# A change to a kernel

A Trainium2 kernel in Tile. Each change is traced through the code before it is run; then its result is given, and at the end why.

## The inputs

From the reference program:

~~~python
D_MODEL = 1024
BATCH = 1
SEQ = 2048
DEPTH = 1
CHUNK = 64
D_MIX = D_MODEL
D_A = D_MIX // 2
D_B = D_MIX - D_A
A_HEADS = 4
A_BLOCK = 128
A_HEAD_DIM = D_A // A_HEADS
B_HEADS = 4
B_DK = D_B // 2
B_DV = D_B
B_HEAD_K = B_DK // B_HEADS
B_HEAD_V = B_DV // B_HEADS
B_GATE_RANK = 16
B_GATE_TAU = 16.0
D_FF = 4 * D_MODEL
D_IN = 2 * D_A + 2 * B_DK + 2 * B_DV + B_GATE_RANK
EPS = 1e-6
kernel_name = "hybrid_gmlp_gla_sqrelu_sandwich"
_drawn_inputs = setup_inputs
def setup_inputs(seed: int = 0) -> dict:
    key = jax.random.key(seed)
    ks = jax.random.split(key, 20)
    n = jax.random.normal
    def gain(k, d):
        return 1.0 + 0.05 * n(k, (DEPTH, d), jnp.float32)
    return {
        "x": n(ks[0], (BATCH, SEQ, D_MODEL), jnp.float32),
        "pre_mix_g": gain(ks[1], D_MODEL),
        "w_in": n(ks[2], (DEPTH, D_MODEL, D_IN), jnp.float32) * D_MODEL ** -0.5,
        "gmlp_ln_g": gain(ks[3], D_A),
        "gmlp_ln_b": 0.02 * n(ks[4], (DEPTH, D_A), jnp.float32),
        "gmlp_ws": n(ks[5], (DEPTH, A_HEADS, A_BLOCK, A_BLOCK), jnp.float32) * A_BLOCK ** -0.5,
        "gmlp_bs": 1.0 + 0.1 * n(ks[6], (DEPTH, A_HEADS, A_BLOCK), jnp.float32),
        "gmlp_out_g": gain(ks[7], D_A),
        "gla_gate_w": n(ks[8], (DEPTH, B_GATE_RANK, B_DK), jnp.float32) * B_GATE_RANK ** -0.5,
        "gla_gate_b": 0.5 * n(ks[9], (DEPTH, B_DK), jnp.float32),
        "gla_out_g": gain(ks[10], B_DV),
        "w_out": n(ks[11], (DEPTH, D_MIX, D_MODEL), jnp.float32) * D_MIX ** -0.5,
        "post_mix_g": gain(ks[12], D_MODEL),
        "pre_ff_g": gain(ks[13], D_MODEL),
        "w_ff1": n(ks[14], (DEPTH, D_MODEL, D_FF), jnp.float32) * D_MODEL ** -0.5,
        "w_ff2": n(ks[15], (DEPTH, D_FF, D_MODEL), jnp.float32) * D_FF ** -0.5,
        "post_ff_g": gain(ks[16], D_MODEL),
    }
def setup_inputs(seed=0):
    import zlib
    import numpy as np
    out = dict(_drawn_inputs(seed))
    spreads = {}
    factors = {'gmlp_ln_g': 10.357,
     'gmlp_ln_b': 25.083,
     'gla_out_g': 2.869,
     'gmlp_bs': 3.854,
     'gmlp_out_g': 2.971}
    for name, (base, spread) in spreads.items():
        noise = np.random.default_rng([zlib.crc32(name.encode()), seed]).standard_normal(out[name].shape)
        drawn = base * np.exp(spread * noise) if base else spread * noise
        out[name] = __import__('jax').numpy.asarray(drawn.astype(out[name].dtype))
    for name, factor in factors.items():
        out[name] = (out[name] * factor).astype(out[name].dtype)
    return out
~~~

## The kernel

This version passes the check below.

~~~python
from contextlib import ExitStack
import numpy as np
import concourse.bass as bass
import concourse.tile as tile
from concourse import mybir
from concourse._compat import with_exitstack
F32 = mybir.dt.float32
F32R = mybir.dt.float32r
U32 = mybir.dt.uint32
AF = mybir.ActivationFunctionType
ALU = mybir.AluOpType
PSUM = bass.MemoryType.PSUM
DRAM = bass.MemoryType.DRAM
P = 128
D = 1024
S = 2048
KT = D // P
DFF = 4 * D
EPS = 1e-6
TB = 512
NB = S // TB
TPB = TB // P
NT = S // P
HALF = 1024
NH = S // HALF
TPH = HALF // P
FG = 4
NBIG = 40
NW = 6
NG = DFF // (P * FG)
GROUPS = {
    "vb": [(1536, 512)],
    "q": [(1024, 256), (2560, 16)],
    "k": [(1280, 256)],
    "g": [(2048, 512)],
    "v": [(512, 512)],
    "u": [(0, 512)],
}
def run_together(main, jobs, width=2, rate=1):
    active = []
    turn = 0
    for todo in main:
        for _ in range(rate if todo is None else todo):
            while len(active) < width and jobs:
                active.append(jobs.pop(0)())
            if not active:
                break
            turn %= len(active)
            if next(active[turn], "end") == "end":
                active.pop(turn)
            else:
                turn += 1
@with_exitstack
def trunk(
    ctx: ExitStack, tc, x, xt, pre_mix_g, w_in, ln_g, ln_b, wst, bst, out_g, gate_w, gate_b,
    w_out, post_mix_g, pre_ff_g, w1, w2, post_ff_g, tri, sel, mask, ident_in, out,
):
    nc = tc.nc
    v, a, pe, pool, dma = nc.vector, nc.scalar, nc.tensor, nc.gpsimd, nc.sync
    ctx.enter_context(tc.manual_schedule(engines={mybir.EngineType.PE}))
    cst = ctx.enter_context(tc.tile_pool(name="cst", bufs=1))
    big = ctx.enter_context(tc.tile_pool(name="big", bufs=NBIG))
    dram = ctx.enter_context(tc.tile_pool(name="dram", bufs=1, space=DRAM))
    ps = ctx.enter_context(tc.tile_pool(name="ps", bufs=4, space=PSUM))
    outp = ctx.enter_context(ExitStack())
    wp = outp.enter_context(tc.tile_pool(name="wp", bufs=1, reuse_waits="tile"))
    mixp = ctx.enter_context(ExitStack())
    mix = mixp.enter_context(tc.tile_pool(name="mix", bufs=1, side="right", reuse_waits="tile"))
    h_d = [dram.tile([P, D], F32, name=f"h_d{i}") for i in range(NT)]
    ht_d = [dram.tile([P, KT, TB], F32, name=f"ht_d{b}") for b in range(NB)]
    mhalf = cst.tile([P, 4], F32, name="mhalf")
    v.memset(mhalf, -0.5)
    gpre = cst.tile([P, KT], F32, name="gpre")
    dma.dma_start(gpre, pre_mix_g)
    ident = cst.tile([P, P], F32, name="ident")
    outg = cst.tile([P, KT], F32, name="outg")
    fgt = cst.tile([P, KT], F32, name="fgt")
    def slot(name, dt=F32):
        return big.tile([P, 512], dt, name=name, tag="big")
    def split_lo(out_lo, src, hi):
        v.tensor_tensor(out_lo, src, hi.bitcast(F32), ALU.subtract)
    def mm3(ps, ahi, alo, bhi, blo, start, stop):
        pe.matmul(ps, ahi, blo, start=start, stop=False)
        pe.matmul(ps, ahi, bhi, start=False, stop=False)
        pe.matmul(ps, alo, bhi, start=False, stop=stop)
    def bank(name, tag="mx"):
        return ps.tile([P, 512], F32, name=name, tag=tag)
    def rsqrt(small, ss, n, scale, name):
        r = small.tile([P, n], F32, name=f"rs_{name}", tag="rs", bufs=6)
        v.tensor_scalar(r, ss, scale, EPS, ALU.mult, ALU.add)
        pool.tensor_tensor(r, r, mhalf[:, :n], ALU.pow)
        return r
    lng = mix.tile([P, 512], F32, name="lng")
    lnb = mix.tile([P, 512], F32, name="lnb")
    gw = mix.tile([16, 256], F32, name="gw")
    gb = mix.tile([P, 256], F32, name="gb")
    wt = mix.tile([P, 512], F32, name="wt")
    bs = mix.tile([P, 4], F32, name="bs")
    msk = mix.tile([P, P], U32, name="msk")
    trif = mix.tile([P, 260], F32, name="trif")
    trir = mix.tile([P, 260], F32R, name="trir")
    stm = [mix.tile([P, 512], F32, name=f"stm{i}") for i in range(2)]
    qtm = [mix.tile([P, 512], F32, name=f"qtm{i}") for i in range(2)]
    pg = wp.tile([P, D], F32, name="pg")
    def consts():
        dma.dma_start(ident, ident_in)
        dma.dma_start(gw, gate_w)
        dma.dma_start(gb, gate_b.partition_broadcast(P))
        dma.dma_start(msk, mask)
        dma.dma_start(trif[:, 0:256], tri)
        dma.dma_start(trif[:, 256:258], sel)
        dma.dma_start(lng, ln_g.partition_broadcast(P))
        dma.dma_start(lnb, ln_b.partition_broadcast(P))
        dma.dma_start(wt, wst)
        dma.dma_start(bs, bst)
        dma.dma_start(outg, out_g)
        dma.dma_start(fgt, pre_ff_g)
        dma.dma_start(pg, post_mix_g.partition_broadcast(P))
        v.tensor_copy(trir[:, 0:258], trif[:, 0:258])
        v.memset(wt.rearrange("p (h i) -> p h i", h=4)[64:P, :, 0:64], 0.0)
        for s in stm + qtm:
            v.memset(s, 0.0)
    def stage(name):
        return wp.tile([P, 512], F32, name=name, tag="ws", bufs=4)
    def load_y(b, k):
        xs = stage(f"xt_{b}_{k}")
        dma.dma_start(xs, xt[k * P:(k + 1) * P, b * TB:(b + 1) * TB])
        hi, lo = slot(f"yh_{b}_{k}", F32R), slot(f"yl_{b}_{k}", F32R)
        a.activation(hi, xs, AF.Copy, scale=gpre[:, k:k + 1])
        v.scalar_tensor_tensor(lo, xs, gpre[:, k:k + 1], hi.bitcast(F32), ALU.mult, ALU.subtract)
        return hi, lo
    def load_w(name, src, cols, k, gain=None):
        st = stage(f"ws_{name}_{k}")
        at = 0
        for c0, c in cols:
            dma.dma_start(st[:, at:at + c], src[k * P:(k + 1) * P, c0:c0 + c])
            at += c
        hi = wp.tile([P, 512], F32R, name=f"wh_{name}_{k}", tag="wh", bufs=NW)
        lo = wp.tile([P, 512], F32R, name=f"wl_{name}_{k}", tag="wl", bufs=NW)
        hi, lo, st = hi[:, :at], lo[:, :at], st[:, :at]
        if gain is None:
            a.copy(hi, st)
            split_lo(lo, st, hi)
        else:
            a.activation(hi, st, AF.Copy, scale=gain)
            v.scalar_tensor_tensor(lo, st, gain, hi.bitcast(F32), ALU.mult, ALU.subtract)
        return hi, lo
    def product(name, ks, lhs, rhs, evac, todo=None):
        pss = None
        for k in ks:
            wh, wl = rhs(k)
            lh = [lhs(k, t) for t in range(TPB)]
            if pss is None:
                pss = [bank(f"pp_{name}_{t}", "mm") for t in range(TPB)]
            for t in range(TPB):
                mm3(pss[t][:, :wh.shape[-1]], *lh[t], wh, wl, k == ks[0], k == ks[-1])
            if k == ks[-1]:
                for t in range(TPB):
                    evac(t, pss[t][:, :wh.shape[-1]])
            yield todo
    def stats_x(b):
        ss = mix.tile([P, TPB], F32, name=f"ssx{b}", tag="ssx", bufs=2)
        for t in range(TPB):
            xr = wp.tile([P, D], F32, name=f"xr_{b}_{t}", tag="xr", bufs=2)
            i = b * TPB + t
            dma.dma_start(xr, x[i * P:(i + 1) * P, :])
            a.activation(xr, xr, AF.Square, accum_out=ss[:, t:t + 1])
        r = mix.tile([P, TPB], F32, name=f"rx{b}", tag="rx", bufs=2)
        v.tensor_scalar(r, ss, 1.0 / D, EPS, ALU.mult, ALU.add)
        pool.tensor_tensor(r, r, mhalf[:, :TPB], ALU.pow)
        return r
    z = {}
    ab = {}
    state = None
    def put(i, src, part):
        pt = bank(f"pt{i}_{part}")
        for k in range(4):
            pe.transpose(pt[:, k * P:(k + 1) * P], src[:, k * P:(k + 1) * P], ident)
        hi, lo = slot(f"abh{i}_{part}", F32R), slot(f"abl{i}_{part}", F32R)
        a.copy(hi, pt)
        split_lo(lo, pt, hi)
        ab[i, part] = (hi, lo)
    def gla(i):
        nonlocal state
        qlr, kk, vb, sg = z.pop(("q", i)), z.pop(("k", i)), z.pop(("vb", i)), z.pop(("g", i))
        p0 = bank(f"lt{i}")
        pe.transpose(p0[0:16, 0:P], qlr[:, 256:272], ident)
        lrt = mix.tile([16, P], F32, name=f"lrt{i}", tag="lrt", bufs=2)
        v.tensor_copy(lrt, p0[0:16, 0:P])
        yield
        p1 = bank(f"gt{i}")
        pe.matmul(p1[:, 0:256], lrt, gw, start=True, stop=True)
        xs = mix.tile([P, 256], F32, name=f"xs{i}", tag="xs", bufs=2)
        v.tensor_tensor(xs, p1[:, 0:256], gb, ALU.add)
        e = mix.tile([P, 256], F32, name=f"e{i}", tag="e", bufs=2)
        a.activation(e, xs, AF.Abs)
        a.activation(e, e, AF.Exp, scale=-1.0)
        a.activation(e, e, AF.Ln, bias=1.0)
        v.scalar_tensor_tensor(xs, xs, 0.0, e, ALU.min, ALU.subtract)
        lah = mix.tile([P, 256], F32R, name=f"lah{i}", tag="lah", bufs=2)
        lal = mix.tile([P, 256], F32R, name=f"lal{i}", tag="lal", bufs=2)
        v.tensor_copy(lah, xs)
        split_lo(lal, xs, lah)
        yield
        p2 = bank(f"cm{i}")
        for n, m in ((0, 0), (256, P)):
            pe.matmul(p2[:, n:n + 256], trir[:, m:m + P], lal, start=True, stop=False)
            pe.matmul(p2[:, n:n + 256], trir[:, m:m + P], lah, start=False, stop=True)
        p3 = bank(f"dc{i}")
        for hf in range(2):
            sl = slice(hf * P, (hf + 1) * P)
            pe.matmul(p3[:, 2 * hf:2 * hf + 2], lal[:, sl], trir[:, 256:258], start=True, stop=False)
            pe.matmul(p3[:, 2 * hf:2 * hf + 2], lah[:, sl], trir[:, 256:258], start=False, stop=True)
        e1 = mix.tile([P, 256], F32, name=f"e1_{i}", tag="e1", bufs=1)
        e2 = mix.tile([P, 256], F32, name=f"e2_{i}", tag="e2", bufs=1)
        e3 = mix.tile([P, 256], F32, name=f"e3_{i}", tag="e3", bufs=1)
        dec = mix.tile([P, 4], F32, name=f"dec{i}", tag="dec", bufs=3)
        a.activation(e1, p2[:, 0:256], AF.Exp)
        a.activation(e2, p2[:, 0:256], AF.Exp, scale=-1.0)
        a.activation(e3, p2[:, 256:512], AF.Exp)
        a.activation(dec, p3[:, 0:4], AF.Exp)
        qe = mix.tile([P, 256], F32, name=f"qe{i}", tag="qe", bufs=2)
        ke = mix.tile([P, 256], F32, name=f"ke{i}", tag="ke", bufs=2)
        kd = mix.tile([P, 256], F32, name=f"kd{i}", tag="kd", bufs=2)
        v.scalar_tensor_tensor(qe, qlr[:, 0:256], 0.125, e1, ALU.mult, ALU.mult)
        v.tensor_tensor(ke, kk, e2, ALU.mult)
        pool.tensor_tensor(kd, kk, e3, ALU.mult)
        yield
        p4 = bank(f"qk{i}")
        for n in range(2):
            pe.transpose(p4[:, n * P:(n + 1) * P], qe[:, n * P:(n + 1) * P], ident)
            pe.transpose(p4[:, 256 + n * P:256 + (n + 1) * P], ke[:, n * P:(n + 1) * P], ident)
        kt = mix.tile([P, 256], F32, name=f"kt{i}", tag="kt", bufs=2)
        a.copy(kt, p4[:, 256:512])
        qt = qtm[i % 2]
        qv = qt.rearrange("p (f h i) -> p f h i", f=2, h=2)
        pv = p4[:, 0:256].rearrange("p (f i) -> p f i", f=2)
        a.copy(qv[0:64, :, 0, :], pv[0:64])
        v.tensor_copy(qv[64:P, :, 1, :], pv[64:P])
        yield
        p5 = bank(f"sc{i}")
        for hf in range(2):
            sl = slice(hf * 256, (hf + 1) * 256)
            pe.matmul(p5[:, sl], kt[:, hf * P:(hf + 1) * P], qt[:, sl], start=True, stop=True)
        sm = stm[i % 2]
        v.copy_predicated(
            sm.rearrange("p (h i) -> p h i", h=4), msk.unsqueeze(1).broadcast_to([P, 4, P]),
            p5.rearrange("p (h i) -> p h i", h=4),
        )
        before = state
        if before is not None:
            sp = mix.tile([P, 256], F32, name=f"sp{i}", tag="sp", bufs=2)
            for hf in range(2):
                v.tensor_scalar(sp[:, hf * P:(hf + 1) * P], before[:, hf * P:(hf + 1) * P],
                                dec[:, 2 * hf:2 * hf + 1], None, ALU.mult)
        if i < NT - 1:
            p7 = bank(f"up{i}")
            for h in range(4):
                p0h, hf = (h % 2) * 64, h // 2
                pe.matmul(p7[p0h:p0h + 64, hf * P:(hf + 1) * P], kd[:, h * 64:(h + 1) * 64],
                          vb[:, h * P:(h + 1) * P], start=True, stop=True)
            state = mix.tile([P, 256], F32, name=f"st{i}", tag="st", bufs=2)
            for hf in range(2):
                sl = slice(hf * P, (hf + 1) * P)
                if before is None:
                    v.tensor_copy(state[:, sl], p7[:, sl])
                else:
                    v.scalar_tensor_tensor(state[:, sl], before[:, sl], dec[:, 2 * hf + 1:2 * hf + 2],
                                           p7[:, sl], ALU.mult, ALU.add)
        yield
        p6 = bank(f"o{i}")
        for h in range(4):
            hs, hf = slice(h * P, (h + 1) * P), h // 2
            pe.matmul(p6[:, hs], sm[:, hs], vb[:, hs], start=True, stop=before is None)
            if before is not None:
                pe.matmul(p6[:, hs], qt[:, hs], sp[:, hf * P:(hf + 1) * P], start=False, stop=True)
        ss = mix.tile([P, 4], F32, name=f"sso{i}", tag="sso", bufs=2)
        for h in range(4):
            a.activation(jk(i, h), p6[:, h * P:(h + 1) * P], AF.Square,
                         accum_out=ss[:, h:h + 1])
        r = rsqrt(mix, ss, 4, 1.0 / P, f"o{i}")
        for h in range(4):
            hs = slice(h * P, (h + 1) * P)
            v.scalar_tensor_tensor(sg[:, hs], p6[:, hs], r[:, h:h + 1], sg[:, hs], ALU.mult, ALU.mult)
        yield
        put(i, sg, 1)
    def jk(i, h):
        return mix.tile([P, P], F32, name=f"jo{i}_{h}", tag="jo", bufs=1)
    def gmlp(i):
        u, vv = z.pop(("u", i)), z.pop(("v", i))
        st = mix.tile([P, 6], F32, name=f"bn{i}", tag="bn", bufs=2)
        v.bn_stats(st, vv)
        mv = mix.tile([P, 2], F32, name=f"mv{i}", tag="mv", bufs=2)
        v.bn_aggr(mv, st)
        r = rsqrt(mix, mv[:, 1:2], 1, 1.0, f"v{i}")
        v.scalar_tensor_tensor(vv, vv, mv[:, 0:1], lng, ALU.subtract, ALU.mult)
        v.scalar_tensor_tensor(vv, vv, r, lnb, ALU.mult, ALU.add)
        yield
        p0 = bank(f"mixd{i}")
        for h in range(4):
            hs = slice(h * P, (h + 1) * P)
            pe.matmul(p0[:, hs], wt[:, hs], vv[:, hs], start=True, stop=True)
        for h in range(4):
            hs = slice(h * P, (h + 1) * P)
            v.scalar_tensor_tensor(u[:, hs], p0[:, hs], bs[:, h:h + 1], u[:, hs], ALU.add, ALU.mult)
        ss = mix.tile([P, 1], F32, name=f"ssa{i}", tag="ssa", bufs=2)
        a.activation(vv, u, AF.Square, accum_out=ss)
        r = rsqrt(mix, ss, 1, 1.0 / 512, f"a{i}")
        v.tensor_scalar(u, u, r, None, ALU.mult)
        yield
        put(i, u, 0)
    mm_out = {}
    def out_evac(b, hf):
        def go(t, pst):
            i = b * TPB + t
            if hf == 0:
                h = wp.tile([P, D], F32, name=f"h{i}", tag="h", bufs=4)
                ss = wp.tile([P, 2], F32, name=f"ssm{i}", tag="ssm", bufs=5)
                mm_out[i] = (h, ss)
            h, ss = mm_out[i]
            cs = slice(hf * 512, (hf + 1) * 512)
            a.activation(h[:, cs], pst, AF.Square, accum_out=ss[:, hf:hf + 1])
            v.tensor_tensor(h[:, cs], pst, pg[:, cs], ALU.mult)
        return go
    def hpost(i):
        b, t = i // TPB, i % TPB
        h, ss = mm_out.pop(i)
        xr = wp.tile([P, D], F32, name=f"xq{i}", tag="xr", bufs=2)
        dma.dma_start(xr, x[i * P:(i + 1) * P, :])
        v.tensor_tensor(ss[:, 0:1], ss[:, 0:1], ss[:, 1:2], ALU.add)
        r = rsqrt(wp, ss[:, 0:1], 1, 1.0 / D, f"m{i}")
        v.scalar_tensor_tensor(h, h, r, xr, ALU.mult, ALU.add)
        dma.dma_start(h_d[i], h)
        a.activation(xr, h, AF.Square, accum_out=ss[:, 1:2])
        r = rsqrt(wp, ss[:, 1:2], 1, 1.0 / D, f"h{i}")
        a.activation(xr, h, AF.Copy, scale=r)
        yield
        for hf in range(2):
            pt = bank(f"ht{i}_{hf}")
            for k in range(4):
                c = hf * 512 + k * P
                pe.transpose(pt[:, k * P:(k + 1) * P], xr[:, c:c + P], ident)
            hs = wp.tile([P, 512], F32, name=f"hts{i}_{hf}", tag="hts", bufs=2)
            v.tensor_tensor(
                hs.rearrange("p (k t) -> p k t", k=4), pt.rearrange("p (k t) -> p k t", k=4),
                fgt[:, hf * 4:hf * 4 + 4].unsqueeze(2).broadcast_to([P, 4, P]), ALU.mult,
            )
            dma.dma_start(ht_d[b][:, hf * 4:hf * 4 + 4, t * P:(t + 1) * P],
                          hs.rearrange("p (k t) -> p k t", k=4))
            if hf == 0:
                yield
    def row(t):
        return slice(t * P, (t + 1) * P)
    def out_proj(b, todo=None):
        for hf in range(2):
            yield from product(
                f"o{b}_{hf}", [4, 5, 6, 7, 0, 1, 2, 3],
                lambda k, t: tuple(z_[:, row(k % 4)] for z_ in ab[b * TPB + t, k // 4]),
                lambda k: load_w(f"o{b}_{hf}", w_out, [(hf * 512, 512)], k, outg[:, k:k + 1]),
                out_evac(b, hf), todo,
            )
    jobs = []
    def stream():
        for b in range(NB):
            ys = {}
            rx = None
            def y(k, t, b=b, ys=ys):
                if k not in ys:
                    ys[k] = load_y(b, k)
                return tuple(z_[:, row(t)] for z_ in ys[k])
            def keep(key, func):
                def go(t, pst):
                    i = b * TPB + t
                    if key in "qk":
                        zt = mix.tile([P, pst.shape[-1]], F32, name=f"z{key}_{i}", tag=f"z{key}", bufs=4)
                    else:
                        zt = slot(f"z{key}_{i}")
                    if func is None:
                        v.tensor_scalar(zt, pst, rx[:, t:t + 1], None, ALU.mult)
                    else:
                        a.activation(zt, pst, func, scale=rx[:, t:t + 1])
                    z[key, i] = zt
                return go
            def group(g, func):
                return product(f"{b}_{g}", range(KT), y,
                               lambda k: load_w(f"{b}_{g}", w_in, GROUPS[g], k), keep(g, func))
            def first():
                nonlocal rx
                if b > 0:
                    rx = stats_x(b)
                for k, todo in enumerate(group("g", AF.Silu)):
                    yield todo
                    if b == 0 and k == KT - 2:
                        rx = stats_x(b)
            yield from first()
            if b == 0:
                consts()
            yield from group("vb", AF.Copy)
            yield from group("q", None)
            yield from group("k", None)
            jobs.extend([lambda i=b * TPB + t: gla(i) for t in range(TPB)])
            if b > 0:
                yield from out_proj(b - 1)
                after = [lambda i=(b - 1) * TPB + t: hpost(i) for t in range(TPB)]
                if b < NB - 1:
                    jobs.extend(after)
            yield from group("v", AF.Gelu_apprx_tanh)
            yield from group("u", AF.Gelu_apprx_tanh)
            new = [lambda i=b * TPB + t: gmlp(i) for t in range(TPB)]
            jobs.extend(new)
            if b == NB - 1:
                jobs.extend(after)
        yield from out_proj(NB - 1, 4)
        yield 99
    run_together(stream(), jobs)
    mixp.close()
    outp_jobs = [lambda i=(NB - 1) * TPB + t: hpost(i) for t in range(TPB)]
    for j in outp_jobs:
        for _ in j():
            pass
    outp.close()
    f = ctx.enter_context(tc.tile_pool(name="f", bufs=1, side="right", reuse_waits="tile"))
    f2 = ctx.enter_context(tc.tile_pool(name="f2", bufs=1, reuse_waits="tile"))
    pfg = f2.tile([P, D], F32, name="pfg")
    dma.dma_start(pfg, post_ff_g.partition_broadcast(P))
    for half in range(NH):
        ht = {}
        def load_ht(j, k):
            st = slot(f"hs{half}_{j}_{k}")
            dma.dma_start(st, ht_d[half * 2 + j][:, k, :])
            hi, lo = slot(f"hth{half}_{j}_{k}", F32R), slot(f"htl{half}_{j}_{k}", F32R)
            a.copy(hi, st)
            split_lo(lo, st, hi)
            ht[j, k] = (hi, lo)
        acc = [None] * TPH
        for g in range(NG):
            fs, w2s = [], []
            for n in range(FG):
                c = g * FG + n
                st = f.tile([P, D], F32, name=f"w1s{half}_{c}", tag="stage", bufs=2)
                dma.dma_start(st, w1[c])
                w1h = f.tile([P, D], F32R, name=f"w1h{half}_{c}", tag="w1h", bufs=2)
                w1l = f.tile([P, D], F32R, name=f"w1l{half}_{c}", tag="w1l", bufs=2)
                a.copy(w1h, st)
                split_lo(w1l, st, w1h)
                fh = f.tile([P, HALF], F32R, name=f"fh{half}_{c}", tag="fh", bufs=FG)
                fl = f.tile([P, HALF], F32R, name=f"fl{half}_{c}", tag="fl", bufs=FG)
                for j in range(2):
                    pf = bank(f"pf{half}_{c}_{j}", "mm")
                    for k in range(KT):
                        if (j, k) not in ht:
                            load_ht(j, k)
                        sl = slice(k * P, (k + 1) * P)
                        mm3(pf, w1h[:, sl], w1l[:, sl], *ht[j, k], k == 0, k == KT - 1)
                    rl = slot(f"rl{half}_{c}_{j}")
                    js = slice(j * TB, (j + 1) * TB)
                    a.activation(rl, pf, AF.Relu)
                    a.activation(fh[:, js], rl, AF.Square)
                    v.scalar_tensor_tensor(rl, pf, 0.0, rl, ALU.max, ALU.mult)
                    split_lo(fl[:, js], rl, fh[:, js])
                fs.append((fh, fl))
            for n in range(FG):
                c = g * FG + n
                st = f.tile([P, D], F32, name=f"w2s{half}_{c}", tag="stage", bufs=2)
                dma.dma_start(st, w2[c * P:(c + 1) * P, :])
                w2h = f2.tile([P, D], F32R, name=f"w2h{half}_{c}", tag="w2h", bufs=FG)
                w2l = f2.tile([P, D], F32R, name=f"w2l{half}_{c}", tag="w2l", bufs=FG)
                a.copy(w2h, st)
                split_lo(w2l, st, w2h)
                w2s.append((w2h, w2l))
            for t in range(TPH):
                i = half * TPH + t
                last = g == NG - 1
                if g == 0:
                    acc[t] = f2.tile([P, D], F32, name=f"acc{half}_{t}", tag="acc", bufs=TPH)
                if last:
                    hr = [slot(f"hr{i}_{hf}") for hf in range(2)]
                    for hf in range(2):
                        dma.dma_start(hr[hf], h_d[i][:, hf * 512:(hf + 1) * 512])
                    ss = f2.tile([P, 2], F32, name=f"ssf{i}", tag="ssf", bufs=2)
                for hf in range(2):
                    cs = slice(hf * 512, (hf + 1) * 512)
                    po = bank(f"po{half}_{g}_{t}_{hf}")
                    for n in range(FG):
                        mm3(po, fs[n][0][:, row(t)], fs[n][1][:, row(t)], w2s[n][0][:, cs], w2s[n][1][:, cs],
                            n == 0, n == FG - 1)
                    if g == 0:
                        a.copy(acc[t][:, cs], po)
                    else:
                        v.tensor_tensor(acc[t][:, cs], acc[t][:, cs], po, ALU.add)
                    if last:
                        jf = slot(f"jf{i}_{hf}")
                        a.activation(jf, acc[t][:, cs], AF.Square, accum_out=ss[:, hf:hf + 1])
                        v.tensor_tensor(acc[t][:, cs], acc[t][:, cs], pfg[:, cs], ALU.mult)
                if last:
                    v.tensor_tensor(ss[:, 0:1], ss[:, 0:1], ss[:, 1:2], ALU.add)
                    r = rsqrt(f2, ss[:, 0:1], 1, 1.0 / D, f"f{i}")
                    for hf in range(2):
                        cs = slice(hf * 512, (hf + 1) * 512)
                        v.scalar_tensor_tensor(hr[hf], acc[t][:, cs], r, hr[hf], ALU.mult, ALU.add)
                        dma.dma_start(out[i * P:(i + 1) * P, cs], hr[hf])
def _constants():
    tau = 16.0
    j, i = np.arange(P)[:, None], np.arange(P)[None, :]
    mid = 64
    tri = np.zeros((P, 256), np.float32)
    tri[:, :P] = np.where((i >= mid) & (j >= mid) & (j <= i), 1 / tau, 0) - np.where(
        (i < mid) & (j > i) & (j < mid), 1 / tau, 0
    )
    tri[:, P:] = np.where(j > i, 1 / tau, 0)
    sel = np.zeros((P, 2), np.float32)
    sel[:mid, 0] = 1 / tau
    sel[:, 1] = 1 / tau
    mask = (j <= i).astype(np.uint32)
    return tri, sel, mask, np.eye(P, dtype=np.float32)
def kernel(x, pre_mix_g, w_in, gmlp_ln_g, gmlp_ln_b, gmlp_ws, gmlp_bs, gmlp_out_g, gla_gate_w, gla_gate_b,
           gla_out_g, w_out, post_mix_g, pre_ff_g, w_ff1, w_ff2, post_ff_g):
    import concourse.bacc as bacc
    from concourse.bass_utils import run_bass_kernel_spmd
    def c(z):
        return np.ascontiguousarray(z)
    x2 = c(np.asarray(x)[0])
    tri, sel, mask, ident = _constants()
    ins = {
        "x": x2,
        "xt": c(x2.T),
        "pre_mix_g": c(np.asarray(pre_mix_g)[0].reshape(KT, P).T),
        "w_in": c(np.asarray(w_in)[0]),
        "ln_g": c(np.asarray(gmlp_ln_g)[0]),
        "ln_b": c(np.asarray(gmlp_ln_b)[0]),
        "wst": c(np.asarray(gmlp_ws)[0].transpose(2, 0, 1).reshape(P, 512)),
        "bst": c(np.asarray(gmlp_bs)[0].T),
        "out_g": c(np.concatenate([np.asarray(gmlp_out_g)[0], np.asarray(gla_out_g)[0]]).reshape(KT, P).T),
        "gate_w": c(np.asarray(gla_gate_w)[0]),
        "gate_b": c(np.asarray(gla_gate_b)[0]),
        "w_out": c(np.asarray(w_out)[0]),
        "post_mix_g": c(np.asarray(post_mix_g)[0]),
        "pre_ff_g": c(np.asarray(pre_ff_g)[0].reshape(KT, P).T),
        "w1": c(np.asarray(w_ff1)[0].reshape(KT, P, DFF // P, P).transpose(2, 1, 0, 3).reshape(DFF // P, P, D)),
        "w2": c(np.asarray(w_ff2)[0]),
        "post_ff_g": c(np.asarray(post_ff_g)[0]),
        "tri": tri,
        "sel": sel,
        "mask": mask,
        "ident": ident,
    }
    nc = bacc.Bacc("TRN2", target_bir_lowering=False, num_devices=1)
    aps = [nc.dram_tensor(f"in_{n}", z.shape, mybir.dt.from_np(z.dtype), kind="ExternalInput").ap()
           for n, z in ins.items()]
    out = nc.dram_tensor("out_0", (S, D), F32, kind="ExternalOutput").ap()
    with tile.TileContext(nc) as tc:
        trunk(tc, *aps, out)
    r = run_bass_kernel_spmd(nc, [{f"in_{n}": z for n, z in ins.items()}], core_ids=[0])
    return r.results[0]["out_0"].reshape(1, S, D)
~~~

## The check

Each version is built for the chip and then run in the instruction-level simulator with its race detector on. The run must end, and the outputs must be finite and agree with the reference within bounds. A version can fail by a data race, a semaphore race, a deadlock, NaN or inf, wrong values, a read of memory that it has not written, or a refusal by the build. The simulator fills memory that was never written with NaN and refuses most reads of bytes that still belong to an earlier tile. Tile gives a tile its slot at its first write; tiles of one tag take their slots in the order in which the code first writes them, while other ready work may be reordered; a deadlock over slots is found when the kernel is built.

## Change 1, to the kernel above

~~~diff
--- before.py
+++ after.py
@@ -25,7 +25,7 @@
 NH = S // HALF
 TPH = HALF // P
 FG = 4
-NBIG = 40
+NBIG = 36
 NW = 6
 NG = DFF // (P * FG)
 GROUPS = {
@@ -36,20 +36,38 @@
     "v": [(512, 512)],
     "u": [(0, 512)],
 }
-def run_together(main, jobs, width=2, rate=1):
-    active = []
-    turn = 0
-    for todo in main:
-        for _ in range(rate if todo is None else todo):
-            while len(active) < width and jobs:
-                active.append(jobs.pop(0)())
-            if not active:
+class Jobs:
+    def __init__(self):
+        self.queue = []
+        self.active = []
+        self.now = 0
+    def add(self, *jobs):
+        self.queue.extend(jobs)
+    def step(self):
+        for j, (fn, most) in enumerate(self.queue):
+            if len(self.active) >= 4:
                 break
-            turn %= len(active)
-            if next(active[turn], "end") == "end":
-                active.pop(turn)
-            else:
-                turn += 1
+            if sum(x[0] == most for x in self.active) < most:
+                self.active.append([most, fn(), 0])
+                self.queue.pop(j)
+                break
+        for x in self.active:
+            if x[2] <= self.now:
+                wait = next(x[1], None)
+                if wait is None:
+                    self.active.remove(x)
+                else:
+                    x[2] = self.now + wait
+                return True
+        return False
+    def tick(self, steps=1):
+        self.now += 1
+        for _ in range(steps):
+            self.step()
+    def drain(self):
+        while self.queue or self.active:
+            if not self.step():
+                self.now += 1
 @with_exitstack
 def trunk(
     ctx: ExitStack, tc, x, xt, pre_mix_g, w_in, ln_g, ln_b, wst, bst, out_g, gate_w, gate_b,
@@ -59,7 +77,7 @@
     v, a, pe, pool, dma = nc.vector, nc.scalar, nc.tensor, nc.gpsimd, nc.sync
     ctx.enter_context(tc.manual_schedule(engines={mybir.EngineType.PE}))
     cst = ctx.enter_context(tc.tile_pool(name="cst", bufs=1))
-    big = ctx.enter_context(tc.tile_pool(name="big", bufs=NBIG))
+    big = ctx.enter_context(tc.tile_pool(name="big", bufs=1))
     dram = ctx.enter_context(tc.tile_pool(name="dram", bufs=1, space=DRAM))
     ps = ctx.enter_context(tc.tile_pool(name="ps", bufs=4, space=PSUM))
     outp = ctx.enter_context(ExitStack())
@@ -75,8 +93,8 @@
     ident = cst.tile([P, P], F32, name="ident")
     outg = cst.tile([P, KT], F32, name="outg")
     fgt = cst.tile([P, KT], F32, name="fgt")
-    def slot(name, dt=F32):
-        return big.tile([P, 512], dt, name=name, tag="big")
+    def slot(name, dt=F32, tag="big"):
+        return big.tile([P, 512], dt, name=name, tag=tag, bufs=4 if tag == "four" else NBIG)
     def split_lo(out_lo, src, hi):
         v.tensor_tensor(out_lo, src, hi.bitcast(F32), ALU.subtract)
     def mm3(ps, ahi, alo, bhi, blo, start, stop):
@@ -145,9 +163,11 @@
             a.activation(hi, st, AF.Copy, scale=gain)
             v.scalar_tensor_tensor(lo, st, gain, hi.bitcast(F32), ALU.mult, ALU.subtract)
         return hi, lo
-    def product(name, ks, lhs, rhs, evac, todo=None):
+    def product(name, ks, lhs, rhs, evac, steps=1, before_k=None):
         pss = None
         for k in ks:
+            if before_k and k in before_k:
+                before_k[k]()
             wh, wl = rhs(k)
             lh = [lhs(k, t) for t in range(TPB)]
             if pss is None:
@@ -157,18 +177,22 @@
             if k == ks[-1]:
                 for t in range(TPB):
                     evac(t, pss[t][:, :wh.shape[-1]])
-            yield todo
+            jobs.tick(steps)
     def stats_x(b):
-        ss = mix.tile([P, TPB], F32, name=f"ssx{b}", tag="ssx", bufs=2)
+        ss = mix.tile([P, 2, TPB], F32, name=f"ssx{b}", tag="ssx", bufs=2)
         for t in range(TPB):
-            xr = wp.tile([P, D], F32, name=f"xr_{b}_{t}", tag="xr", bufs=2)
-            i = b * TPB + t
-            dma.dma_start(xr, x[i * P:(i + 1) * P, :])
-            a.activation(xr, xr, AF.Square, accum_out=ss[:, t:t + 1])
+            for hf in range(2):
+                xr = stage(f"xr_{b}_{t}_{hf}")
+                i = b * TPB + t
+                dma.dma_start(xr, x[i * P:(i + 1) * P, hf * 512:(hf + 1) * 512])
+                a.activation(xr, xr, AF.Square, accum_out=ss[:, hf, t:t + 1])
+        ss, s2 = ss[:, 0, :], ss[:, 1, :]
+        v.tensor_tensor(ss, ss, s2, ALU.add)
         r = mix.tile([P, TPB], F32, name=f"rx{b}", tag="rx", bufs=2)
         v.tensor_scalar(r, ss, 1.0 / D, EPS, ALU.mult, ALU.add)
         pool.tensor_tensor(r, r, mhalf[:, :TPB], ALU.pow)
         return r
+    jobs = Jobs()
     z = {}
     ab = {}
     state = None
@@ -187,7 +211,7 @@
         pe.transpose(p0[0:16, 0:P], qlr[:, 256:272], ident)
         lrt = mix.tile([16, P], F32, name=f"lrt{i}", tag="lrt", bufs=2)
         v.tensor_copy(lrt, p0[0:16, 0:P])
-        yield
+        yield 1
         p1 = bank(f"gt{i}")
         pe.matmul(p1[:, 0:256], lrt, gw, start=True, stop=True)
         xs = mix.tile([P, 256], F32, name=f"xs{i}", tag="xs", bufs=2)
@@ -201,7 +225,7 @@
         lal = mix.tile([P, 256], F32R, name=f"lal{i}", tag="lal", bufs=2)
         v.tensor_copy(lah, xs)
         split_lo(lal, xs, lah)
-        yield
+        yield 3
         p2 = bank(f"cm{i}")
         for n, m in ((0, 0), (256, P)):
             pe.matmul(p2[:, n:n + 256], trir[:, m:m + P], lal, start=True, stop=False)
@@ -225,7 +249,7 @@
         v.scalar_tensor_tensor(qe, qlr[:, 0:256], 0.125, e1, ALU.mult, ALU.mult)
         v.tensor_tensor(ke, kk, e2, ALU.mult)
         pool.tensor_tensor(kd, kk, e3, ALU.mult)
-        yield
+        yield 2
         p4 = bank(f"qk{i}")
         for n in range(2):
             pe.transpose(p4[:, n * P:(n + 1) * P], qe[:, n * P:(n + 1) * P], ident)
@@ -237,7 +261,7 @@
         pv = p4[:, 0:256].rearrange("p (f i) -> p f i", f=2)
         a.copy(qv[0:64, :, 0, :], pv[0:64])
         v.tensor_copy(qv[64:P, :, 1, :], pv[64:P])
-        yield
+        yield 1
         p5 = bank(f"sc{i}")
         for hf in range(2):
             sl = slice(hf * 256, (hf + 1) * 256)
@@ -267,7 +291,7 @@
                 else:
                     v.scalar_tensor_tensor(state[:, sl], before[:, sl], dec[:, 2 * hf + 1:2 * hf + 2],
                                            p7[:, sl], ALU.mult, ALU.add)
-        yield
+        yield 2
         p6 = bank(f"o{i}")
         for h in range(4):
             hs, hf = slice(h * P, (h + 1) * P), h // 2
@@ -282,7 +306,7 @@
         for h in range(4):
             hs = slice(h * P, (h + 1) * P)
             v.scalar_tensor_tensor(sg[:, hs], p6[:, hs], r[:, h:h + 1], sg[:, hs], ALU.mult, ALU.mult)
-        yield
+        yield 2
         put(i, sg, 1)
     def jk(i, h):
         return mix.tile([P, P], F32, name=f"jo{i}_{h}", tag="jo", bufs=1)
@@ -295,7 +319,7 @@
         r = rsqrt(mix, mv[:, 1:2], 1, 1.0, f"v{i}")
         v.scalar_tensor_tensor(vv, vv, mv[:, 0:1], lng, ALU.subtract, ALU.mult)
         v.scalar_tensor_tensor(vv, vv, r, lnb, ALU.mult, ALU.add)
-        yield
+        yield 2
         p0 = bank(f"mixd{i}")
         for h in range(4):
             hs = slice(h * P, (h + 1) * P)
@@ -307,8 +331,12 @@
         a.activation(vv, u, AF.Square, accum_out=ss)
         r = rsqrt(mix, ss, 1, 1.0 / 512, f"a{i}")
         v.tensor_scalar(u, u, r, None, ALU.mult)
-        yield
+        yield 2
         put(i, u, 0)
+    def finish(b, part):
+        while b >= 0 and any((i, part) not in ab for i in range(b * TPB, (b + 1) * TPB)):
+            if not jobs.step():
+                jobs.now += 1
     mm_out = {}
     def out_evac(b, hf):
         def go(t, pst):
@@ -325,7 +353,7 @@
     def hpost(i):
         b, t = i // TPB, i % TPB
         h, ss = mm_out.pop(i)
-        xr = wp.tile([P, D], F32, name=f"xq{i}", tag="xr", bufs=2)
+        xr = wp.tile([P, D], F32, name=f"xq{i}", tag="xr", bufs=3)
         dma.dma_start(xr, x[i * P:(i + 1) * P, :])
         v.tensor_tensor(ss[:, 0:1], ss[:, 0:1], ss[:, 1:2], ALU.add)
         r = rsqrt(wp, ss[:, 0:1], 1, 1.0 / D, f"m{i}")
@@ -334,7 +362,7 @@
         a.activation(xr, h, AF.Square, accum_out=ss[:, 1:2])
         r = rsqrt(wp, ss[:, 1:2], 1, 1.0 / D, f"h{i}")
         a.activation(xr, h, AF.Copy, scale=r)
-        yield
+        yield 3
         for hf in range(2):
             pt = bank(f"ht{i}_{hf}")
             for k in range(4):
@@ -348,81 +376,64 @@
             dma.dma_start(ht_d[b][:, hf * 4:hf * 4 + 4, t * P:(t + 1) * P],
                           hs.rearrange("p (k t) -> p k t", k=4))
             if hf == 0:
-                yield
+                yield 1
+        ab[i, 2] = True
     def row(t):
         return slice(t * P, (t + 1) * P)
-    def out_proj(b, todo=None):
+    def out_proj(b, steps=2):
         for hf in range(2):
-            yield from product(
+            product(
                 f"o{b}_{hf}", [4, 5, 6, 7, 0, 1, 2, 3],
                 lambda k, t: tuple(z_[:, row(k % 4)] for z_ in ab[b * TPB + t, k // 4]),
                 lambda k: load_w(f"o{b}_{hf}", w_out, [(hf * 512, 512)], k, outg[:, k:k + 1]),
-                out_evac(b, hf), todo,
+                out_evac(b, hf), steps, {0: lambda: finish(b, 0), 3: lambda: finish(b - 1, 2)},
             )
-    jobs = []
-    def stream():
-        for b in range(NB):
-            ys = {}
-            rx = None
-            def y(k, t, b=b, ys=ys):
-                if k not in ys:
-                    ys[k] = load_y(b, k)
-                return tuple(z_[:, row(t)] for z_ in ys[k])
-            def keep(key, func):
-                def go(t, pst):
-                    i = b * TPB + t
-                    if key in "qk":
-                        zt = mix.tile([P, pst.shape[-1]], F32, name=f"z{key}_{i}", tag=f"z{key}", bufs=4)
-                    else:
-                        zt = slot(f"z{key}_{i}")
-                    if func is None:
-                        v.tensor_scalar(zt, pst, rx[:, t:t + 1], None, ALU.mult)
-                    else:
-                        a.activation(zt, pst, func, scale=rx[:, t:t + 1])
-                    z[key, i] = zt
-                return go
-            def group(g, func):
-                return product(f"{b}_{g}", range(KT), y,
-                               lambda k: load_w(f"{b}_{g}", w_in, GROUPS[g], k), keep(g, func))
-            def first():
-                nonlocal rx
-                if b > 0:
-                    rx = stats_x(b)
-                for k, todo in enumerate(group("g", AF.Silu)):
-                    yield todo
-                    if b == 0 and k == KT - 2:
-                        rx = stats_x(b)
-            yield from first()
-            if b == 0:
-                consts()
-            yield from group("vb", AF.Copy)
-            yield from group("q", None)
-            yield from group("k", None)
-            jobs.extend([lambda i=b * TPB + t: gla(i) for t in range(TPB)])
-            if b > 0:
-                yield from out_proj(b - 1)
-                after = [lambda i=(b - 1) * TPB + t: hpost(i) for t in range(TPB)]
-                if b < NB - 1:
-                    jobs.extend(after)
-            yield from group("v", AF.Gelu_apprx_tanh)
-            yield from group("u", AF.Gelu_apprx_tanh)
-            new = [lambda i=b * TPB + t: gmlp(i) for t in range(TPB)]
-            jobs.extend(new)
-            if b == NB - 1:
-                jobs.extend(after)
-        yield from out_proj(NB - 1, 4)
-        yield 99
-    run_together(stream(), jobs)
+    for b in range(NB):
+        ys = {}
+        def y(k, t):
+            if k not in ys:
+                ys[k] = load_y(b, k)
+            return tuple(z_[:, row(t)] for z_ in ys[k])
+        def keep(key, func):
+            def go(t, pst):
+                i = b * TPB + t
+                if key in "qk":
+                    zt = mix.tile([P, pst.shape[-1]], F32, name=f"z{key}_{i}", tag=f"z{key}", bufs=4)
+                else:
+                    zt = slot(f"z{key}_{i}", tag="four" if key == "g" else "big")
+                if func is None:
+                    v.tensor_scalar(zt, pst, rx[:, t:t + 1], None, ALU.mult)
+                else:
+                    a.activation(zt, pst, func, scale=rx[:, t:t + 1])
+                z[key, i] = zt
+            return go
+        def group(g, func):
+            product(f"{b}_{g}", range(KT), y, lambda k: load_w(f"{b}_{g}", w_in, GROUPS[g], k), keep(g, func), 2,
+                    {KT - 1: lambda: finish(b - 1, 1)} if g == "g" and b > 0 else None)
+        tiles = range(b * TPB, (b + 1) * TPB)
+        rx = stats_x(b)
+        if b == 0:
+            group("g", AF.Silu)
+            consts()
+        group("vb", AF.Copy)
+        group("q", None)
+        group("k", None)
+        if b > 0:
+            group("g", AF.Silu)
+        jobs.add(*((lambda i=i: gla(i), 2) for i in tiles))
+        if b > 0:
+            out_proj(b - 1)
+            post = [(lambda i=i - TPB: hpost(i), 3) for i in tiles]
+            if b < NB - 1:
+                jobs.add(*post)
+        group("v", AF.Gelu_apprx_tanh)
+        group("u", AF.Gelu_apprx_tanh)
+        jobs.add(*((lambda i=i: gmlp(i), 4) for i in tiles))
+    jobs.add(*post)
+    out_proj(NB - 1, 4)
     mixp.close()
-    outp_jobs = [lambda i=(NB - 1) * TPB + t: hpost(i) for t in range(TPB)]
-    for j in outp_jobs:
-        for _ in j():
-            pass
-    outp.close()
+    jobs.add(*((lambda i=i: hpost(i), 3) for i in tiles))
     f = ctx.enter_context(tc.tile_pool(name="f", bufs=1, side="right", reuse_waits="tile"))
-    f2 = ctx.enter_context(tc.tile_pool(name="f2", bufs=1, reuse_waits="tile"))
-    pfg = f2.tile([P, D], F32, name="pfg")
-    dma.dma_start(pfg, post_ff_g.partition_broadcast(P))
     for half in range(NH):
         ht = {}
         def load_ht(j, k):
@@ -458,7 +469,14 @@
                     a.activation(fh[:, js], rl, AF.Square)
                     v.scalar_tensor_tensor(rl, pf, 0.0, rl, ALU.max, ALU.mult)
                     split_lo(fl[:, js], rl, fh[:, js])
+                    jobs.tick(2)
                 fs.append((fh, fl))
+            if half == 0 and g == 0:
+                jobs.drain()
+                outp.close()
+                f2 = ctx.enter_context(tc.tile_pool(name="f2", bufs=1, reuse_waits="tile"))
+                pfg = f2.tile([P, D], F32, name="pfg")
+                dma.dma_start(pfg, post_ff_g.partition_broadcast(P))
             for n in range(FG):
                 c = g * FG + n
                 st = f.tile([P, D], F32, name=f"w2s{half}_{c}", tag="stage", bufs=2)
@@ -474,7 +492,7 @@
                 if g == 0:
                     acc[t] = f2.tile([P, D], F32, name=f"acc{half}_{t}", tag="acc", bufs=TPH)
                 if last:
-                    hr = [slot(f"hr{i}_{hf}") for hf in range(2)]
+                    hr = [slot(f"hr{i}_{hf}", tag="four") for hf in range(2)]
                     for hf in range(2):
                         dma.dma_start(hr[hf], h_d[i][:, hf * 512:(hf + 1) * 512])
                     ss = f2.tile([P, 2], F32, name=f"ssf{i}", tag="ssf", bufs=2)
~~~

### Trace

1. Hunks in order.
 - `NBIG` 40→36.
 - `run_together` becomes class `Jobs`: a clock, at most 4 active jobs, a cap per kind (2, 3 or 4).
 - `big` pool gets `bufs=1`; `slot` passes 36 for "big" and 4 for the new tag "four".
 - `product` is no longer a generator: it takes `before_k` hooks and calls `jobs.tick(steps)`.
 - `stats_x` uses half-width "ws" stages and `ss` of [P,2,TPB].
 - The bare yields become `yield n`. `finish(b, part)` is new.
 - `xr` goes from 2 to 3 bufs; `hpost` sets `ab[i, 2]`.
 - `stream` is inlined, with `g` moved after `k` for b>0 and put in "four".
 - The last `hpost` jobs move into the feed-forward loop, with `f2` and `pfg` opened after a drain.
 - `hr` uses "four".

2. `Jobs` timing, run for `gla` (cap 2, two steps a tick). Tick 1: A is added and runs phase 1 (wait 1), then B. The following phases come at ticks 2, 5, 7, 8 and 10, and `put` at tick 12. C and D start at tick 13 and finish at tick 24. A precedes B in `active` with equal waits, so B never overtakes A; C starts only when a slot among two opens. `state` is therefore updated in tile order, and `qtm[i % 2]`, `stm[i % 2]` meet a same-parity job only after the earlier one has ended.

3. Could `out_proj` read a missing `ab` key? It begins at k=4, part 1. For b<3 the next block's `g` runs `{KT - 1: lambda: finish(b - 1, 1)}` first. For `out_proj(NB - 1, 4)` no hook covers part 1, but block 3's `gla` jobs were added before `out_proj(2)` (16 ticks), then v and u (16 more): 32 ticks against 24 needed. At that start the gmlp of block 2 and hpost of block 1 have had at least 32 ticks with two steps each, so neither slows them. Part 0 is covered by `{0: lambda: finish(b, 0)...`. The keys exist.

4. Does "big" overflow 36 in code order? A tile whose last reader comes later in the code counts as live.
 - Block 0: ys 16, vb 4, v 4, some ab. u is evacuated after the last ys matmuls. The maximum stays under 36.
 - Block 1, vb group: ys 16. Old v and u total 8 and turn into ab part 0, also 8. Old gla C and D finish p6 at tick 22, so their vb tiles are dead, and they `put` at tick 24. At vb evacuation (before tick 24's jobs): 16 + 8 + 4 + 4 = 32; after the puts 36. Exactly the limit.
 - In `gmlp`, `vv` is dead before `put` and `u` after its transposes, so two tiles exchange for two.

5. The next danger is `out_proj(0)` in block 1, entered at 36: ys 16, vb 4, ab(0) 16. A new gla's `put` needs two slots. Its tick is 12, meaning hf=1's fourth k. The order `[4, 5, 6, 7, 0, 1, 2, 3]` makes that k=7, after whose matmuls all eight part-1 tiles are dead. p6 ran at tick 10, so two vb tiles are dead as well. Live: 16 + 2 + 8 + 4 = 30. The `finish` hooks could have advanced the clock sooner, but their jobs had already ended (step 3), so they do not step. Blocks 2 and 3 repeat this count.

6. v and u evacuations in later blocks: ys 16, vb up to 4, ab part 1 up to 8, v 4 gives at most 32. In the feed-forward, ht hi/lo is 32 with one `st`, or with one `rl` or `jf`: within 36. Half 1's ht tiles follow the last reads of half 0's in PE order. Nothing overflows.

7. "four": block b's `g` evacuation needs `sg` of block b-1 released. `finish(b - 1, 1)` runs at k=7 before `evac`, and `put` has by then issued the transposes that last read `sg`. `hr` takes two per tile, released by the output DMA.

8. `zq`, `zk` bufs=4: block 1's q evacuation is 16 ticks into that block; C and D read `qlr` and `kk` in phase 3 at tick 17 overall, the first tick of block 1. Later blocks have more slack. Closed.

9. `hpost`: cap 3 and `xr` bufs=3, each `xr` held from the first step to the third. `h` bufs=4 and `ssm` bufs=5: `3: lambda: finish(b - 1, 2)` runs before the evacuation at the last k, so all four older `h` have been consumed. Block 3's `post` is added before `out_proj(3)`, so `finish(2, 2)` ends. `bn` and `mv` with four gmlp active: each is consumed within its own step. No cycle.

10. `stats_x`: each half is loaded, squared in place, with `accum_out=ss[:, hf, t:t + 1]`, a [P,1] operand. All eight columns are written before `v.tensor_tensor(ss, ss, s2, ALU.add)`. VectorE and ScalarE are both legal on these SBUF operands. `rx` exists before any `keep` reads it.

11. Space while `wp` and `f` coexist, small tiles padded to 32 B: cst 640; big 40 × 2048 = 81920. `wp`: pg 4096, ws 8192, wh and wl 24576, xr 12288, h 16384, hts 4096, ssm 160, rs 192 = 69984. `f`: stage 8192, w1h and w1l 16384, fh and fl 32768 = 57344. Total 209888 against about 208 KiB, the usable space per partition on the Trainium skill's SBUF page. The passing version's `f` plus `f2` peak is 209792, so the peak grows by 96 bytes. The mixing phase sums to roughly 205.8 KB.

12. Closing `mix` before the last `hpost`: its rsqrt tiles come from `wp`, and gla and gmlp are done (`finish(3, 0)`, step 3). `f` opens on the right where `mix` was, with `reuse_waits="tile"`. `jobs.drain()` precedes `outp.close()`, then `f2` opens before `w2h`, `acc` and `pfg` are used. Half 0 reads `ht_d[0]` and `ht_d[1]`, written long before; half 1 reads `ht_d[2]` and `[3]`, all written in code before the drain ends. `h_d` likewise.

13. PSUM: "mm" 4 plus "mx" 4 is 8 banks. Every job step evacuates its `mx` banks before yielding, and ticks come after `pf` or `pss` has been evacuated. PE is in code order and each bank's evacuation stands in the code before the next matmul that reuses the bank, so a bank waits on a later matmul only if its evacuation does. Tile orders bank accesses between engines.

14. Closures: `y`, `keep` and `group` use `b`, `ys`, `rx` synchronously inside one block; queued lambdas bind `i=i`. `out_proj` and `hpost` have their own `b`.

15. No fault emerges. The riskiest access is the gla `put` into "big" during `out_proj`, closed by the k order and tick 12; next is the 36-of-36 count in the vb group and the space total with about 3 KiB spare. A slot deadlock would be the first thing to suspect if a count is off. Forecast: it should pass.

Verdict before the run: it passes the check (chance of passing: 83 in 100).

### Result

The version passed the check.

## Why change 1 passed

A near version deadlocked:

~~~text
DeadlockException: Deadlock detected!
Tile xq11_7780 (needed by I-7781, InstDMACopy from kernel.py::357) is waiting for a slot of tag 'xr' of pool 'wp' (bufs=3); all of that tag's slots are held by xq10_7627, xq8_7601, xq9_7614.
Tile hr2_0_12203 (needed by I-12205, InstDMACopy from kernel.py::496) is waiting for a slot of tag 'four' of pool 'big' (bufs=4); all of that tag's slots are held by hr0_0_12109, hr0_1_12110, hr1_0_12156, hr1_1_12157.
Tile h15_7706 (needed by I-7708, InstActivation from kernel.py::350) is waiting for a slot of tag 'h' of pool 'wp' (bufs=4); all of that tag's slots are held by h11_6615, h12_7694, h13_7698, h14_7702.
[cut]
~~~

From that version to this one:

~~~diff
--- before.py
+++ after.py
@@ -335,5 +335,5 @@
         put(i, u, 0)
     def finish(b, part):
-        while any((i, part) not in ab for i in range(b * TPB, (b + 1) * TPB)):
+        while b >= 0 and any((i, part) not in ab for i in range(b * TPB, (b + 1) * TPB)):
             if not jobs.step():
                 jobs.now += 1
@@ -378,4 +378,5 @@
             if hf == 0:
                 yield 1
+        ab[i, 2] = True
     def row(t):
         return slice(t * P, (t + 1) * P)
@@ -386,5 +387,5 @@
                 lambda k, t: tuple(z_[:, row(k % 4)] for z_ in ab[b * TPB + t, k // 4]),
                 lambda k: load_w(f"o{b}_{hf}", w_out, [(hf * 512, 512)], k, outg[:, k:k + 1]),
-                out_evac(b, hf), steps, {0: lambda: finish(b, 0)},
+                out_evac(b, hf), steps, {0: lambda: finish(b, 0), 3: lambda: finish(b - 1, 2)},
             )
     for b in range(NB):
~~~

The riskiest place is tag `h` (`bufs=4`) in `out_proj`. The `hf == 0` evacuation writes four new `h` tiles at its last k. The four from the previous block are freed only once their `hpost` jobs have read them.

The line that holds is `3: lambda: finish(b - 1, 2)`. It runs before the k=3 matmuls, so every older `hpost` is in the code before that evacuation. `ab[i, 2] = True` marks each job's end. `b >= 0` stops `finish(-1, 2)` from looping over keys that never appear.

The near version lacked these lines. Its message shows `h15_7706` waiting while `h11_6615` still holds a slot. `xq8_7601`, `xq9_7614` and `xq10_7627` precede that write, but `xq11_7780` follows it and waits for one of their `xr` slots. With a cap of 3, `hpost(11)` starts only after an older one ends. Likely the closing link is TensorE, kept in code order: the held `xq` tiles await transposes behind `hf=1` matmuls, which need the "mm" bank that `h15`'s evacuation must empty. The `hr2_0_12203` wait is likely downstream.

The deciding rule, from the task and the message, is that a tag's slots go out in code order, so when all of the tag's slots are held, the code that releases one must come before the new first write whenever PE order links the two.

On a chip. No chip run of this version is shown, and a pass in the simulator leaves that open.

The trace in hindsight. The forecast was right. Step 9 decided it: it names `3: lambda: finish(b - 1, 2)` and says the older `h` tiles are consumed before the evacuation. Step 13 is false in "ticks come after `pf` or `pss` has been evacuated". `product` calls `jobs.tick(steps)` after every k but evacuates `pss` only at the last, so seven of eight ticks come with the four "mm" banks open. Jobs take "mx" banks, so no fault follows. The other counts recompute: 32 then 36 slots in step 4, 30 in step 5, and 209888 bytes in step 11 against about 208 KiB. Step 15 ranked the "big" `put` as riskiest; the near run broke at `h`. The pass settles the doubts over the 36 slots and the space.

To carry over. When deferred jobs release tiles that a main loop re-allocates, check that the code of every releasing job whose slot is needed, because the tag has no other free one, comes before the new first write that needs it, above all where an engine kept in code order links the two.
